# A change to a kernel

A Trainium2 kernel in Tile for eight cores. Each change is traced through the code before it is run; then its result is given, and at the end why.

## The inputs

From the reference program:

~~~python
D_MODEL = 1024
BATCH = 1
SEQ = 512
DEPTH = 2
CTX_LEN = 256
GRID_W = 64
MIX_W = D_MODEL
N_GROUPS = 4
GROUP_W = MIX_W // N_GROUPS
IN_W = 8 * GROUP_W
NA_HEADS = 4
NA_HEAD_DIM = GROUP_W // NA_HEADS
NA_ROWS = 8
NA_COLS = 16
CONV_K = 3
FOURIER_HEADS = 4
FOURIER_DIM = GROUP_W // FOURIER_HEADS
S5_CH = 16
S5_GROUPS = GROUP_W // S5_CH
S5_STATE = 64
PEER_HEADS = 8
PEER_KEYS = 128
PEER_EXPERTS = PEER_KEYS * PEER_KEYS
PEER_TOPK = 16
PEER_QDIM = 256
PEER_HALF = PEER_QDIM // 2
PEER_CHUNK = 128
N_MOD = 6
EPS = 1e-6
NEG = -1e30
kernel_name = "hybrid_natten_conv_fnet_s5_peer_dit"
_drawn_inputs = setup_float32
def setup_float32(seed: int = 0) -> dict:
    key = jax.random.key(0)
    ks = iter(jax.random.split(key, 40))
    f32 = jnp.float32
    def nrm(shape, s):
        return jax.random.normal(next(ks), shape, f32) * s
    D = D_MODEL
    n_idx = jnp.arange(S5_STATE, dtype=f32)
    return {
        "x": nrm((BATCH, SEQ, D), 1.0),
        "c": nrm((BATCH, D), 1.0),
        "ctx": nrm((BATCH, CTX_LEN, D), 1.0),
        "c_ctx": nrm((D,), 1.0),
        "ada_w": nrm((DEPTH, D, N_MOD * D), 0.5 * D ** -0.5),
        "ada_b": nrm((DEPTH, N_MOD * D), 0.02),
        "norm1_g": 1.0 + nrm((DEPTH, D), 0.02),
        "norm2_g": 1.0 + nrm((DEPTH, D), 0.02),
        "w_in": nrm((DEPTH, D, IN_W), D ** -0.5),
        "na_rpb": nrm((DEPTH, NA_HEADS, 2 * NA_ROWS - 1, 2 * NA_COLS - 1), 0.02),
        "conv_w": nrm((DEPTH, CONV_K, GROUP_W), CONV_K ** -0.5),
        "s5_a_re": -0.5 + nrm((DEPTH, 2, S5_GROUPS, S5_STATE), 0.01),
        "s5_a_im": math.pi * n_idx + nrm((DEPTH, 2, S5_GROUPS, S5_STATE), 0.01),
        "s5_b_re": nrm((DEPTH, 2, S5_GROUPS, S5_STATE, S5_CH), (2.0 * S5_CH) ** -0.5),
        "s5_b_im": nrm((DEPTH, 2, S5_GROUPS, S5_STATE, S5_CH), (2.0 * S5_CH) ** -0.5),
        "s5_c_re": nrm((DEPTH, 2, S5_GROUPS, S5_CH, S5_STATE), (2.0 * S5_STATE) ** -0.5),
        "s5_c_im": nrm((DEPTH, 2, S5_GROUPS, S5_CH, S5_STATE), (2.0 * S5_STATE) ** -0.5),
        "s5_log_dt": jax.random.uniform(next(ks), (DEPTH, 2, S5_GROUPS), f32,
                                        minval=math.log(1e-3), maxval=math.log(1e-1)),
        "s5_d": nrm((DEPTH, GROUP_W), 1.0),
        "s5_w_glu": nrm((DEPTH, GROUP_W, GROUP_W), GROUP_W ** -0.5),
        "grp_g": 1.0 + nrm((DEPTH, N_GROUPS, GROUP_W), 0.02),
        "w_out": nrm((DEPTH, MIX_W, D), MIX_W ** -0.5),
        "peer_wq": nrm((DEPTH, D, PEER_HEADS * PEER_QDIM), D ** -0.5),
        "peer_keys": nrm((DEPTH, PEER_HEADS, 2, PEER_KEYS, PEER_HALF), PEER_HALF ** -0.5),
        "peer_u": nrm((DEPTH, PEER_EXPERTS, D), D ** -0.5),
        "peer_v": nrm((DEPTH, PEER_EXPERTS, D), 1.0),
        "final_g": 1.0 + nrm((D,), 0.02),
    }
def setup_float32(seed=0):
    import zlib
    import numpy as np
    out = dict(_drawn_inputs(seed))
    spreads = {}
    factors = {}
    for name, (base, spread) in spreads.items():
        noise = np.random.default_rng([zlib.crc32(name.encode()), seed]).standard_normal(out[name].shape)
        drawn = base * np.exp(spread * noise) if base else spread * noise
        out[name] = __import__('jax').numpy.asarray(drawn.astype(out[name].dtype))
    for name, factor in factors.items():
        out[name] = (out[name] * factor).astype(out[name].dtype)
    return out
def setup_inputs():
    return {k: jnp.asarray(v).astype(jnp.bfloat16) for k, v in setup_float32(0).items()}
~~~

## The kernel

This version passes the check below. Parts that the changes do not touch are left out, as marked.

~~~python
import numpy as np
import ml_dtypes
import concourse.bass as bass
from concourse import mybir
BF = mybir.dt.bfloat16
F32 = mybir.dt.float32
FH = mybir.dt.float16
I32 = mybir.dt.int32
AF = mybir.ActivationFunctionType
OP = mybir.AluOpType
AX = mybir.AxisListType
GROUPS = [list(range(8))]
EPS = 1e-6
SEGS = [(0, 1, 16, 0), (1, 2, 8, 16), (2, 4, 5, 24), (4, 8, 3, 34), (8, 16, 1, 46)]
NCAND = 54
def input_shard_spec():
    ax = ("core_a", "core_b", "hbm")
    return {
        "ada_w": (None, None, ax),
        "ada_b": (None, ax),
        "peer_u": (None, ax, None),
        "peer_v": (None, ax, None),
    }
def _bf(a):
    return np.ascontiguousarray(a).astype(ml_dtypes.bfloat16)
def _consts():
    f8 = np.float64
# ... lines 28 to 81 left out
    io = np.broadcast_to(np.arange(128, dtype=np.int32)[None, :], (128, 128))
    return dict(cb128=_bf(cb128), sel=_bf(sel.reshape(32, 2048)), cs64=cs64.astype(np.float16), hc=hc.astype(np.float16),
                fc=np.ascontiguousarray(fc), gsel=_bf(gsel), io=np.ascontiguousarray(io).astype(np.int32))
def kernel(tc, ins, outs):
    with (
        tc.sbuf_pool(name="pers", bufs=1) as pers,
        tc.sbuf_pool(name="wts", bufs=1) as wts,
        tc.psum_pool(name="psum", bufs=1) as psum,
        tc.tile_pool(name="dram", bufs=1, space=bass.MemoryType.DRAM) as dpool,
    ):
        K(tc, ins, outs, pers, wts, psum, dpool).run()
class K:
    def __init__(self, tc, ins, outs, pers, wts, psum, dpool):
        self.tc, self.nc, self.ins, self.outs = tc, tc.nc, ins, outs
        self.pers, self.wts, self.psum, self.dpool = pers, wts, psum, dpool
    def mm2(self, shape=(128, 2, 512), dt=F32):
        return self.psum.tile(list(shape), dt, name="mm2", tag="mm2", bufs=2)
    def sm(self, shape, dt=F32):
        return self.psum.tile(list(shape), dt, name="sm", tag="sm", bufs=4)
    def bc(self, outt, inn, stream=None, **kw):
        red = "reduce" in kw
        with self.tc.collective(replica_groups=GROUPS, shared_outs=[outt], shared_ins=[inn] if red else [],
                                sems=1, stream=stream) as cc:
            (recv,) = cc.sems
            inc = cc.remote_dma_broadcast_einops(outt, inn, remote_sem=recv, **kw)
            cc.wait_inc(recv, inc, acquire=[outt], acquire_for_writing=[inn] if red else [])
    def fill(self, engs="av"):
        for e in engs:
            if self.fillers:
                self.fillers.pop(0)(self.nc.scalar.copy if e == "a" else self.nc.vector.tensor_copy)
    def gate(self, ap):
        self.ngate = getattr(self, "ngate", 0) + 1
        d = self.dpool.tile([1, ap.shape[-1]], ap.dtype, name=f"gate{self.ngate}")
        self.nc.sync.dma_start(out=d[:], in_=ap)
    def run(self):
        nc, ins, pers = self.nc, self.ins, self.pers
        self.pid = nc.partition_id()
        self.half = self.pid % 2
        self.hd = self.pid // 2
        E = mybir.EngineType
        eng = {E.PE, E.DVE, E.Activation, E.SP}
        self.fillers = []
        with self.tc.sbuf_pool(name="ph_a", bufs=1) as ph:
            with self.tc.manual_schedule(engines=eng):
                self.mods = [None, None]
                self.s5 = [None, None]
                self.bias = [None, None]
                self.win, self.wglu, self.diag = [None, None], [None, None], [None, None]
                self.load_consts(ph)
                self.prep0(ph)
                self.small_dma(0)
                self.ada(ph, 0)
                self.layer0_norm(ph)
                h2 = self.merge(ph, 0)
        with self.tc.sbuf_pool(name="ph_b", bufs=1) as ph:
            with self.tc.manual_schedule(engines=eng):
                self.peer(ph, 0, h2)
                self.next_norm(ph)
        with self.tc.sbuf_pool(name="ph_c", bufs=1) as ph:
            with self.tc.manual_schedule(engines=eng):
                self.gate(self.hT[0:1, 0, 0, 0:2])
                self.fill("avavav")
                self.load_wq_a(1)
                self.front(ph, 1)
                h2 = self.merge(ph, 1)
        with self.tc.sbuf_pool(name="ph_d", bufs=1) as ph:
            with self.tc.manual_schedule(engines=eng):
                self.peer(ph, 1, h2)
                self.final(ph)
    def load_consts(self, ph):
        nc, ins, pers, pid = self.nc, self.ins, self.pers, self.pid
        cst = _consts()
        dr = {k: nc.inline_tensor(v, name="c_" + k) for k, v in cst.items()}
        vrA = ph.tile([44, 128], BF, name="vrA")
        vrB = ph.tile([56, 128], BF, name="vrB")
        nc.vector.memset(vrB[:], 0.0)
        self.xt = []
        for i in range(6):
            t = self.wts.tile([128, 1024], BF, name="UT", tag="UT", bufs=21)
            src = ins["x"][0, 128 * i:128 * i + 128, :] if i < 4 else ins["ctx"][0, 128 * (i - 4):128 * (i - 4) + 128, :]
            self.xt.append((t, src))
        nc.sync.dma_start(out=vrA[0:8, :], in_=ins["c"][0, :].rearrange("(a b) -> a b", b=128))
        nc.sync.dma_start(out=vrA[8:16, :], in_=ins["c_ctx"][:].rearrange("(a b) -> a b", b=128))
        cb = pers.tile([128, 1024], BF, name="cb")
        nc.sync.dma_start(out=cb[:], in_=dr["cb128"][:, :])
        for i in range(2):
            nc.sync.dma_start(out=self.xt[i][0][:], in_=self.xt[i][1])
        nc.sync.dma_start(out=vrA[16:32, :], in_=ins["norm1_g"][:, :].rearrange("l (a b) -> (l a) b", b=128))
        nc.sync.dma_start(out=vrA[32:44, :], in_=ins["ada_b"][:, :].rearrange("l (a b) -> (l a) b", b=128))
        for i in range(2, 6):
# ... lines 172 to 181 left out
        idh = pers.tile([128, 128], FH, name="identh")
        nc.vector.tensor_copy(idh[:], self.ident)
        self.identh = idh[:]
        self.ones = pers.tile([128, 128], BF, name="ones")
        nc.vector.memset(self.ones[:], 1.0)
        self.epst = pers.tile([128, 1], F32, name="epst")
        nc.vector.memset(self.epst[:], EPS)
        pv = self.sm([128, 44], BF)
        nc.tensor.transpose(pv[:], vrA[:], self.ident[0:44, 0:44])
        self.vec = pers.tile([128, 100], F32, name="vec")
        nc.vector.tensor_copy(self.vec[:, 0:44], pv[:])
        def rows(lo, n, ap):
            nc.gpsimd.dma_start(out=vrB[lo - 44:lo - 44 + n, 0:ap.shape[-1]], in_=ap)
        fcst = pers.tile([128, 132], F32, name="fcst")
        gs = pers.tile([2, 128], BF, name="gsel")
        ld = pers.tile([2, 4], BF, name="ldt")
        rows(84, 4, ins["s5_a_re"][:, :, bass.ds(pid * 2, 2), :].rearrange("l d g p -> (l d) (g p)"))
        rows(88, 4, ins["s5_a_im"][:, :, bass.ds(pid * 2, 2), :].rearrange("l d g p -> (l d) (g p)"))
        with nc.allow_non_contiguous_dma("tiny"):
            nc.gpsimd.dma_start(out=ld[:], in_=ins["s5_log_dt"][:, :, bass.ds(pid * 2, 2)].rearrange("l d g -> g (l d)"))
        nc.gpsimd.dma_start(out=fcst[:], in_=dr["fc"][:, :])
        nc.gpsimd.dma_start(out=gs[:], in_=dr["gsel"][:, :])
        rows(44, 16, ins["norm2_g"][:, :].rearrange("l (a b) -> (l a) b", b=128))
        rows(60, 8, ins["final_g"][:].rearrange("(a b) -> a b", b=128))
# ... lines 206 to 208 left out
        crow = ph.tile([128, 128], BF, name="crow")
        for ri, nm in enumerate(("s5_c_re", "s5_c_im")):
            for li in range(2):
                for d in range(2):
                    lo = 64 * ri + 32 * li + 16 * d
                    (nc.gpsimd if li == 0 else nc.sync).dma_start(
                        out=crow[lo:lo + 16, :].rearrange("h (g p) -> h g p", g=2),
                        in_=ins[nm][li, d, bass.ds(pid * 2, 2), :, :].rearrange("g h p -> h g p"))
        self.brow = pers.tile([128, 2, 2, 2, 16], BF, name="brow")
        for ri, nm in enumerate(("s5_b_re", "s5_b_im")):
            nc.gpsimd.dma_start(out=self.brow[:, ri, :, :, :].rearrange("p l d h -> p (l d) h"),
                                in_=ins[nm][:, :, bass.ds(pid * 2, 2), :, :].rearrange("l d g p h -> (g p) (l d) h"))
        self.sel = pers.tile([32, 2, 8, 128], BF, name="sel")
        nc.sync.dma_start(out=self.sel[:].rearrange("p g s c -> p (g s c)"), in_=dr["sel"][:, :])
        self.cs64 = pers.tile([128, 128], FH, name="cs64")
        nc.sync.dma_start(out=self.cs64[:], in_=dr["cs64"][:, :])
        hcst = pers.tile([128, 2624], FH, name="hcst")
# ... lines 226 to 228 left out
        wmb = pers.tile([128, 64], BF, name="wmb")
        self.wm = wmb[:]
        nc.gpsimd.tensor_scalar(wmb[:], hcst[:, 2560:2624], 1.0e30, None, OP.mult)
        self.io = pers.tile([128, 128], I32, name="io")
        nc.sync.dma_start(out=self.io[:], in_=dr["io"][:, :])
# ... lines 234 to 236 left out
        self.itj = pers.tile([128, 128, 12], BF, name="itj")
        nc.gpsimd.iota(self.itj[:], [[1, 128], [0, 12]], base=0, channel_multiplier=0,
                       allow_small_or_imprecise_dtypes=True)
    def consts_b(self):
        nc, pers = self.nc, self.pers
        vrB, gs, ld, crow = self.cb_
        pv = self.sm([128, 56], BF)
        nc.tensor.transpose(pv[:], vrB[:], self.ident[0:56, 0:56])
        nc.vector.tensor_copy(self.vec[:, 44:100], pv[:])
        pl = self.sm([128, 4])
        nc.tensor.matmul(pl[:], lhsT=gs[:], rhs=ld[:], start=True, stop=True)
        self.dt = pers.tile([128, 4], F32, name="dt")
        nc.scalar.activation(self.dt[:], pl[:], AF.Exp)
        pc = self.sm([128, 128], BF)
        nc.tensor.transpose(pc[:], crow[:], self.ident)
        self.cvec = pers.tile([128, 2, 2, 2, 16], F32, name="cvec")
        nc.vector.tensor_copy(self.cvec[:].rearrange("p a b c d -> p (a b c d)"), pc[:])
    def load_ada(self, ph, li):
        ws = []
        for q in range(3):
            w = ph.tile([128, 8, 256], BF, name="adaw", tag="adaw", bufs=3)
            self.nc.sync.dma_start(
                out=w[:], in_=self.ins["ada_w"][li, :, 256 * q:256 * q + 256].rearrange("(k p) c -> p k c", p=128))
            ws.append(w)
        self.adaw[li] = ws
    def prep0(self, ph):
        nc, ins, pid = self.nc, self.ins, self.pid
        own = ph.tile([128, 1024], BF, name="own")
        nc.sync.dma_start(out=own[0:64, :], in_=ins["x"][0, bass.ds(pid * 64, 64), :])
        nc.sync.dma_start(out=own[64:96, :], in_=ins["ctx"][0, bass.ds(pid * 32, 32), :])
        self.xT = self.pers.tile([128, 8, 96], F32, name="xT")
        self.own = own
        self.ss0 = ph.tile([128, 6], F32, name="ss0")
        junk = self.wts.tile([128, 1024], BF, name="UT", tag="UT", bufs=21)
        for i in range(6):
            nc.scalar.activation(junk[:], self.xt[i][:], AF.Square, accum_out=self.ss0[:, i:i + 1])
        th = ph.tile([128, 16], F32, name="siluth")
        nc.scalar.activation(th[:], self.vec[:, 0:16], AF.Tanh, scale=0.5)
        nc.vector.tensor_scalar(th[:], th[:], 0.5, 0.5, OP.mult, OP.add)
        self.sil = self.pers.tile([128, 8, 2], FH, name="sil")
        nc.vector.tensor_tensor(self.sil[:].rearrange("p k s -> p s k"),
                                th[:].rearrange("p (s k) -> p s k", s=2),
                                self.vec[:, 0:16].rearrange("p (s k) -> p s k", s=2), OP.mult)
    def ring(self):
        return self.wts.tile([128, 8, 256], BF, name="ring", tag="ring", bufs=5)
    def ada(self, ph, li):
        nc, ins, pers = self.nc, self.ins, self.pers
        if li not in self.adaw:
            self.load_ada(ph, li)
        ws = self.adaw[li]
        ps = self.sm([128, 6, 2])
        for j in range(6):
            for k in range(8):
                nc.tensor.matmul(ps[:, j, :], lhsT=ws[j // 2][:, k, (j % 2) * 128:(j % 2) * 128 + 128],
                                 rhs=self.sil[:, k, :], start=(k == 0), stop=(k == 7))
        ms = ph.tile([128, 6, 2], F32, name=f"modsend{li}")
        nc.vector.tensor_tensor(ms[:], ps[:], self.vec[:, 32 + 6 * li:38 + 6 * li][:, :, None].to_broadcast([128, 6, 2]), OP.add)
        ma = pers.tile([128, 8, 6, 2], F32, name=f"modall{li}")
        self.bc(ma[:], ms[:], repeat="R p j s -> S p R j s")
        self.ma = getattr(self, "ma", {})
        self.ma[li] = ma
    def ada_recv(self, li):
        nc, ins, pers, ma = self.nc, self.ins, self.pers, self.ma[li]
        m = ma[:].rearrange("p r j s -> p (r j) s").rearrange("p (m k) s -> p m k s", m=6)
        es1 = pers.tile([128, 8, 2], F32, name=f"es1_{li}")
        es2 = pers.tile([128, 8, 2], F32, name=f"es2_{li}")
        for es, mi, vo in ((es1, 1, 16), (es2, 4, 44)):
            nc.vector.scalar_tensor_tensor(es[:], m[:, mi], 1.0,
                                           self.vec[:, vo + 8 * li:vo + 8 * li + 8][:, :, None].to_broadcast([128, 8, 2]),
                                           OP.add, OP.mult)
        self.mods[li] = dict(sh1=m[:, 0], es1=es1[:], g1=m[:, 2], sh2=m[:, 3], es2=es2[:], g2=m[:, 5])
    def layer0_norm(self, ph):
        nc = self.nc
        ss = self.ss0
        rstd = ph.tile([128, 6], F32, name="rstd0")
        self.tc.keep_in_program_order(nc.scalar.preload_act_table_set("natural_log_exp_and_others"))
        nc.scalar.activation(rstd[:], ss[:], AF.Ln, scale=1.0 / 1024, bias=self.epst[:, 0:1])
        nc.scalar.activation(rstd[:], rstd[:], AF.Exp, scale=-0.5)
        for i in range(6):
            nc.vector.tensor_scalar(self.xt[i][:], self.xt[i][:], rstd[:, i:i + 1], None, OP.mult)
        self.consts_b()
        self.s5tab(ph)
        self.ada_recv(0)
        self.gate(self.mods[0]["es1"][0:1, 0, :])
        self.load_keys(0)
        self.start_uv(0)
        self.load_wo(0)
        self.load_wq_a(0)
        hT = self.wts.tile([128, 8, 8, 96], FH, name="hall", tag="hall", bufs=1)
        self.hT = hT
        md = self.mods[0]
        for k in range(8):
            ps = self.sm([128, 768], BF)
            for i in range(6):
                nc.tensor.transpose(ps[:, 128 * i:128 * i + 128], self.xt[i][:, 128 * k:128 * k + 128], self.ident)
            nc.vector.tensor_scalar(hT[:, :, k, 0:64], ps[:, 0:512].rearrange("p (r t) -> p r t", t=64),
                                    md["es1"][:, k, 0:1], md["sh1"][:, k, 0:1], OP.mult, OP.add)
            nc.scalar.activation(hT[:, :, k, 64:96], ps[:, 512:768].rearrange("p (r t) -> p r t", t=32), AF.Identity,
                                 bias=md["sh1"][:, k, 1:2], scale=md["es1"][:, k, 1:2])
        self.small_post(0)
        self.s5mat_a(ph, 0, nc.vector)
        self.s5mat_b(ph, 0, nc.gpsimd)
        self.s5mm_a(ph, 0)
        self.front(ph, 0)
        ps = self.sm([128, 8, 96], BF)
        for k in range(8):
            nc.tensor.transpose(ps[:, k, :], self.own[0:96, 128 * k:128 * k + 128], self.ident[0:96, 0:96])
        nc.vector.tensor_copy(self.xT[:], ps[:])
    def win_dma(self, li):
        nc, ins, pid, hd = self.nc, self.ins, self.pid, self.hd
        w = self.wts.tile([128, 8, 384], BF, name="win", tag="win", bufs=1)
        wv = ins["w_in"][li, :, :].rearrange("(k p) c -> p k c", p=128)
        for src, n, off in ((pid * 32 + 768, 32, 256), (pid * 32 + 1024, 32, 288), (pid * 32 + 1280, 32, 320),
                            (pid * 32 + 1792, 32, 352), (hd * 64, 64, 0), (hd * 64 + 256, 64, 64),
                            (hd * 64 + 512, 64, 128), (hd * 64 + 1536, 64, 192)):
            nc.sync.dma_start(out=w[:, :, off:off + n], in_=wv[:, :, bass.ds(src, n)])
        self.win[li] = w
    def small_dma(self, li):
        nc, ins, pid, hd = self.nc, self.ins, self.pid, self.hd
        if li == 0:
            self.win_dma(0)
        pz = self.pers.tile([15, 128], BF, name=f"rpbz{li}")
        nc.vector.memset(pz[:], 0.0)
        nc.sync.dma_start(out=pz[:, 48:79], in_=ins["na_rpb"][li, bass.ds(hd, 1), :, :].rearrange("o a b -> (o a) b"))
        pd = self.dpool.tile([16, 128], BF, name=f"rpbd{li}")
        nc.sync.dma_start(out=pd[0:15, :], in_=pz[:])
        g = self.pers.tile([128, 2, 256], BF, name=f"wglu{li}")
        nc.sync.dma_start(out=g[:], in_=ins["s5_w_glu"][li, :, :].rearrange("(k p) c -> p k c", p=128))
        self.wglu[li] = g
        br = []
        for i in range(2):
            b = self.pers.tile([128, 8, 64], BF, name=f"brev{li}_{i}")
            for rr in range(4):
                base = 128 * (7 - 4 * i - rr) + 32
                src = pd[:, :].rearrange("a b -> (a b)")[bass.ds(base - 32 * self.half, 1)]
                src = bass.AP(tensor=src.tensor, offset=src.offset, ap=[[1, 32], [128, 8], [1, 64]])
                nc.sync.dma_start(out=b[32 * rr:32 * rr + 32, :, :], in_=src)
            br.append(b)
        self.bias[li] = br
    def small_post(self, li):
        nc = self.nc
        for i in range(2):
            b = self.bias[li][i]
            nc.gpsimd.tensor_tensor(b[:], self.wm[:, None, :].to_broadcast([128, 8, 64]), b[:], OP.add)
        dg = self.pers.tile([96, 3, 32], BF, name=f"diag{li}")
        for k in range(3):
            nc.vector.tensor_scalar(dg[64:96, k, :], self.ident[0:32, 0:32], self.vec[0:32, 94 + 3 * li + k:95 + 3 * li + k], None, OP.mult)
        self.diag[li] = dg
    def s5tab(self, ph):
        nc, pers = self.nc, self.pers
        V = nc.vector
        are = self.vec[:, 84:88]
        aim = self.vec[:, 88:92]
        dt = self.dt[:]
        uid = [0]
        big = ["t15a", "t15b", "t15c", "t15d", "zt"]
        def T(shape, d=F32, p=ph):
            uid[0] += 1
            if shape[-1] == 96:
                return p.tile(shape, d, name=f"s5t_{uid[0]}", tag=big.pop(0))
            return p.tile(shape, d, name=f"s5t_{uid[0]}")
        lam = T([128, 2, 4])
        V.tensor_tensor(lam[:, 0, :], are, dt, OP.mult)
        V.tensor_tensor(lam[:, 1, :], aim, dt, OP.mult)
        V.tensor_scalar(lam[:, 1, :], lam[:, 1, :], float(1.0 / (2 * np.pi)), None, OP.mult)
        n_ = 18
        sh = [128, 2, 2, n_]
        nt = self.ntab[:, None, :, :].to_broadcast(sh)
        l4 = lambda q: lam[:, q, :].rearrange("p (l d) -> p l d", l=2)[:, :, :, None].to_broadcast(sh)
        mag = T(sh)
        V.tensor_tensor(mag[:], nt, l4(0), OP.mult)
        nc.scalar.activation(mag[:], mag[:], AF.Exp)
        tw = float(2 * np.pi * (1 - 2e-7))
        fl = lambda x: x.rearrange("p a b c -> p (a b c)")
        def turns(turn, shape, pairs):
# ... lines 412 to 434 left out
        t8 = T(s8)
        k8 = T(s8, I32)
        f8 = T(s8)
        V.tensor_copy(k8[:], ph_[:, :, :, 16:17])
        V.tensor_copy(f8[:], k8[:])
        V.tensor_tensor(t8[:], ph_[:, :, :, 16:17], f8[:], OP.subtract)
        s96 = [128, 2, 2, 96]
        phc = T(s96)
        V.tensor_tensor(phc[:], self.ctab[:, None, None, :].to_broadcast(s96), t8[:].to_broadcast(s96), OP.mult)
        cosT = pers.tile(s96, F32, name="cosT")
        sinT = pers.tile(s96, F32, name="sinT")
        turns(phc[:], s96, (cosT[:], sinT[:]))
        V.tensor_tensor(pre[:], pre[:], mag[:], OP.mult)
        V.tensor_tensor(pim[:], pim[:], mag[:], OP.mult)
        dat0 = pers.tile([128, 2, 2, 2, 96], F32, name="dat0")
        for li in range(2):
            V.tensor_copy(dat0[:, li], mag[:, li, :, 16:17][:, :, :, None].to_broadcast([128, 2, 2, 96]))
        V.memset(dat0[:].rearrange("p l d r c -> p (l d r) c")[:, :, 0:1], 0.0)
        s4 = [128, 4]
        den = T(s4)
        tmp = T(s4)
        V.tensor_tensor(den[:], are, are, OP.mult)
        V.tensor_tensor(tmp[:], aim, aim, OP.mult)
        V.tensor_tensor(den[:], den[:], tmp[:], OP.add)
        V.reciprocal(den[:], den[:])
        nr = T(s4)
        v4_ = lambda x: x.rearrange("p l d n -> p (l d) n")
        V.tensor_scalar(nr[:], v4_(pre[:])[:, :, 17], -1.0, None, OP.add)
        wre = T(s4)
        wim = T(s4)
        ni = v4_(pim[:])[:, :, 17]
        V.tensor_tensor(wre[:], nr[:], are, OP.mult)
        V.tensor_tensor(tmp[:], ni, aim, OP.mult)
        V.tensor_tensor(wre[:], wre[:], tmp[:], OP.add)
        V.tensor_tensor(wre[:], wre[:], den[:], OP.mult)
        V.tensor_tensor(wim[:], ni, are, OP.mult)
        V.tensor_tensor(tmp[:], nr[:], aim, OP.mult)
        V.tensor_tensor(wim[:], wim[:], tmp[:], OP.subtract)
        V.tensor_tensor(wim[:], wim[:], den[:], OP.mult)
        s16 = [128, 4, 16]
        bre = self.brow[:, 0].rearrange("p l d h -> p (l d) h")
        bim = self.brow[:, 1].rearrange("p l d h -> p (l d) h")
        bbr = T(s16)
        bbi = T(s16)
        t16 = T(s16)
        wr_, wi_ = wre[:][:, :, None].to_broadcast(s16), wim[:][:, :, None].to_broadcast(s16)
        V.tensor_tensor(bbr[:], bre, wr_, OP.mult)
        V.tensor_tensor(t16[:], bim, wi_, OP.mult)
        V.tensor_tensor(bbr[:], bbr[:], t16[:], OP.subtract)
# ... lines 484 to 487 left out
    def s5mat_a(self, ph, li, E):
        nc, pers, tab = self.nc, self.pers, self.tab
        V = nc.vector
        pre, pim = tab["pre"][:, li], tab["pim"][:, li]
        bbr, bbi = tab["bbr"][:, 2 * li:2 * li + 2, :], tab["bbi"][:, 2 * li:2 * li + 2, :]
        def T(shape, nm, d=F32):
            if li == 0 and nm in ("s5mt", "s5mu"):
                return ph.tile(shape, d, name=nm, tag="pT", bufs=2)
            if li == 0 and nm == "s5mf":
                return ph.tile(shape, d, name=nm, tag="big3", bufs=1)
            nm = {"s5mt": "s5mv", "s5mu": "s5mw"}.get(nm, nm)
            return ph.tile(shape, d, name=nm, tag=nm if nm in ("s5mv", "s5mw", "s5mL", "s5mR") else nm + str(li))
        sh = [128, 2, 8, 16]
        tt = T(sh, "s5mt")
        tt2 = T(sh, "s5mu")
        L = T([128, 2, 2, 8, 16], "s5mL", FH)
        def P(x, lo):
            return x[:, :, lo:lo + 8][:, :, :, None].to_broadcast(sh)
        def B(x):
            return x[:, :, None, :].to_broadcast(sh)
        def comb(out, a, b, c, d, op):
            E.tensor_tensor(tt[:], a, b, OP.mult)
            E.tensor_tensor(tt2[:], c, d, OP.mult)
            E.tensor_tensor(out, tt[:], tt2[:], op)
        comb(L[:, :, 0], P(pre, 0), B(bbr), P(pim, 0), B(bbi), OP.subtract)
        comb(L[:, :, 1], P(pre, 0), B(bbi), P(pim, 0), B(bbr), OP.add)
        self.s5[li] = dict(L=L, cos=tab["cos"][:, li], sin=tab["sin"][:, li], dat0=tab["dat0"][:, li])
    def s5mat_b(self, ph, li, E):
        nc, pers, tab = self.nc, self.pers, self.tab
        V = nc.vector
        pre, pim = tab["pre"][:, li], tab["pim"][:, li]
        bbr, bbi = tab["bbr"][:, 2 * li:2 * li + 2, :], tab["bbi"][:, 2 * li:2 * li + 2, :]
        def T(shape, nm, d=F32):
            if li == 0 and nm in ("s5mv", "s5mw"):
                return ph.tile(shape, d, name=nm, tag="pT", bufs=2)
            if li == 0 and nm == "s5mf":
                return ph.tile(shape, d, name=nm, tag="big3", bufs=1)
            nm = {"s5mt": "s5mv", "s5mu": "s5mw"}.get(nm, nm)
            return ph.tile(shape, d, name=nm, tag=nm if nm in ("s5mv", "s5mw", "s5mL", "s5mR") else nm + str(li))
        sh = [128, 2, 8, 16]
        tt = T(sh, "s5mv")
        tt2 = T(sh, "s5mw")
        Rr = T([128, 2, 2, 8, 16], "s5mR", FH)
        Cs = pers.tile([128, 2, 2, 128], FH, name=f"Cs{li}")
        cre, cim = self.cvec[:, 0, li], self.cvec[:, 1, li]
        def P(x, lo):
            return x[:, :, lo:lo + 8][:, :, :, None].to_broadcast(sh)
        def B(x):
            return x[:, :, None, :].to_broadcast(sh)
        def comb(out, a, b, c, d, op):
            E.tensor_tensor(tt[:], a, b, OP.mult)
            E.tensor_tensor(tt2[:], c, d, OP.mult)
            E.tensor_tensor(out, tt[:], tt2[:], op)
        rf = T([128, 2, 2, 8, 16], "s5mf")
        comb(rf[:, :, 0], P(pre, 8), B(cre), P(pim, 8), B(cim), OP.subtract)
        comb(rf[:, :, 1], P(pre, 8), B(cim), P(pim, 8), B(cre), OP.add)
        E.tensor_copy(Rr[:, :, 0], rf[:, :, 0])
        E.tensor_scalar(Rr[:, :, 1], rf[:, :, 1], -1.0, None, OP.mult)
        a8r = pre[:, :, 16:17][:, :, :, None].to_broadcast(sh)
        a8i = pim[:, :, 16:17][:, :, :, None].to_broadcast(sh)
        cs4 = Cs[:].rearrange("p d r (t h) -> p d r t h", t=8)
        comb(cs4[:, :, 0], rf[:, :, 0], a8r, rf[:, :, 1], a8i, OP.subtract)
        comb(tt[:], rf[:, :, 1], a8r, rf[:, :, 0], a8i, OP.add)
        E.tensor_scalar(cs4[:, :, 1], tt[:], -1.0, None, OP.mult)
        self.s5[li].update(Rr=Rr, Cs=Cs)
    def s5mm_a(self, ph, li):
        nc, pers, s5 = self.nc, self.pers, self.s5[li]
        L = s5["L"]
        LT = pers.tile([128, 2, 2, 128], FH, name=f"LT{li}")
        ps = self.sm([128, 4, 128], FH)
        for q in range(4):
            nc.tensor.transpose(ps[:, q, :], L[:, q // 2, q % 2].rearrange("p s h -> p (s h)"), self.identh)
        nc.vector.tensor_copy(LT[:].rearrange("p d r c -> p (d r c)"), ps[:].rearrange("p q c -> p (q c)"))
        s5["LT"] = LT
    def s5mm_b(self, ph, li):
        nc, pers, s5 = self.nc, self.pers, self.s5[li]
        L, Rr = s5["L"], s5["Rr"]
        M = pers.tile([128, 2, 128], FH, name=f"M{li}")
        ms = ph.tile([128, 2, 2, 128], F32, name="s5ms", tag="s5ms")
# ... lines 567 to 573 left out
        for g in range(2):
            nc.scalar.copy(ms[:, g], pms[g][:])
        nc.gpsimd.tensor_tensor(ms[:], ms[:], self.maskfb[:, None, :, :].to_broadcast([128, 2, 2, 128]), OP.mult)
        nc.gpsimd.tensor_tensor(M[:], ms[:, :, 0, :], ms[:, :, 1, :], OP.add)
        s5["M"] = M
    def front(self, ph, li):
        nc, hT, win, s5 = self.nc, self.hT, self.win[li], self.s5[li]
        full = li == 0
        V, A = nc.vector, nc.scalar
# ... lines 583 to 585 left out
        def proj(lo, m):
            ps = self.mm2()
            for n in range(2):
                for k in range(8):
                    nc.tensor.matmul(ps[0:m, n, 0:384], lhsT=win[:, k, lo:lo + m], rhs=hT[:, 4 * n:4 * n + 4, k, :],
                                     start=(k == 0), stop=(k == 7))
            return ps
        nq = 3 if full else 2
        T = 96 if full else 64
        tA = 48 if full else 32
        sndA = ph.tile([128, 8, tA], FH, name="sndA")
        sndB = ph.tile([64, 8, T], BF, name="sndB")
        z = ph.tile([96, 771], BF, name="zcv")
        nc.gpsimd.memset(z[64:96, :], 0.0)
        H = ph.tile([128, 2, 2, 96], FH, name="s5H")
        nc.gpsimd.memset(H[:, 0, :, 0:1], 0.0)
        nc.gpsimd.memset(H[:, 1, :, 31:32], 0.0)
        ps = proj(256, 128)
        uF = ph.tile([32, 768], FH, name="uF", tag="t15a")
        A.copy(xv(uF[:, 256:768]), v4(ps, 96, 32)[:, :, :, 0:64])
        A.copy(cv(uF[:, 0:256]), v4(ps, 96, 32)[:, :, :, 64:96])
        c0 = ph.tile([32, 768], FH, name="cv0")
        c1 = ph.tile([96, 768], FH, name="cv1")
# ... lines 609 to 620 left out
        Ug = ph.tile([128, 2, 96], FH, name="Ug")
        V.tensor_copy(Ug[:], up[:])
        qs = ph.tile([64, 3, 128], FH, name="qs")
        kT = ph.tile([64, 768], FH, name="kT", tag="t15b")
# ... lines 625 to 637 left out
        b = ph.tile([128, 2, 2, 96], F32, name="s5b")
# ... lines 639 to 643 left out
        def scores(i):
            S = self.mm2((128, 1024))
            if i < 2:
                nc.tensor.matmul(S[:, 0:512], lhsT=qs[:, i, :], rhs=kT[:, 0:512], start=True, stop=False)
                nc.tensor.matmul(S[:, 0:512], lhsT=self.perm, rhs=self.bias[li][i][:].rearrange("p a b -> p (a b)"),
                                 start=False, stop=True)
            nc.tensor.matmul(S[:, 512:768], lhsT=qs[:, i, :], rhs=kT[:, 512:768], start=True, stop=True)
            return S
        def smax(i, S):
            lo = 0 if i < 2 else 512
            mx = ph.tile([128, 4], F32, name="mx", tag="mx", bufs=3)
            V.reduce_max(mx[:, 0:1], S[:, lo:768], axis=AX.X)
            V.tensor_scalar(mx[:, 1:2], mx[:, 0:1], -1.0, None, OP.mult)
            P = ph.tile([128, 768], FH, name="P", tag="P", bufs=2)
            A.activation(P[:, lo:768], S[:, lo:768], AF.Exp, bias=mx[:, 1:2], accum_out=mx[:, 2:3])
            return mx, P
        def pnorm(i, mx, P):
            lo = 0 if i < 2 else 512
            V.reciprocal(mx[:, 3:4], mx[:, 2:3])
            V.tensor_scalar(P[:, lo:768], P[:, lo:768], mx[:, 3:4], None, OP.mult)
            pt = self.sm([128, 6, 128], FH)
            for kt in range(lo // 128, 6):
                nc.tensor.transpose(pt[:, kt, :], P[:, 128 * kt:128 * kt + 128], self.identh)
            return pt
        def pev(i, pt, eng):
            k0 = 0 if i < 2 else 4
            pT = ph.tile([128, 6, 128], FH, name="pT", tag="pT", bufs=2)
            eng(pT[:, k0:6, :], pt[:, k0:6, :])
            return pT
        def pout(i, pT):
            k0 = 0 if i < 2 else 4
            for kt in range(k0, 6):
                nc.tensor.matmul(po[:, i, :], lhsT=vt[:, kt, :], rhs=pT[:, kt, :], start=(kt == k0), stop=(kt == 5))
# ... lines 677 to 684 left out
        vv = ph.tile([128, 2, 2, 96], F32, name="s5v")
        t1, t2, t3, t4 = (ph.tile([128, 2, 96], F32, name=f"s5t{q}") for q in range(4))
# ... lines 687 to 692 left out
        gg = ph.tile([128, 2, 2, 96], F32, name="s5g")
# ... lines 694 to 699 left out
        vF = ph.tile([64, 768], FH, name="vF", tag="t15c")
        A.copy(xv(vF[:, 0:512]), v4(pv, 0, 64)[:, :, :, 0:64])
        A.copy(cv(vF[:, 512:768]), v4(pv, 0, 64)[:, :, :, 64:96])
        zF = ph.tile([128, 768], FH, name="zF", tag="t15d")
# ... lines 704 to 709 left out
        vt = ph.tile([128, 6, 64], FH, name="vt")
# ... lines 711 to 725 left out
        Yg = ph.tile([128, 2, 96], FH, name="Yg")
        yps = []
        for g in range(2):
# ... lines 729 to 731 left out
            for d in range(2):
                for r in range(2):
                    nc.tensor.matmul(yp[:], lhsT=s5["Cs"][sl, d, r, :], rhs=H[sl, d, r, :],
                                     start=False, stop=(d == 1 and r == 1))
            yps.append(yp)
        for g in range(2):
            V.tensor_copy(Yg[:, g, :], yps[g][:])
        yo = ph.tile([32, 768], F32, name="s5y", tag="big3", bufs=1)
# ... lines 740 to 748 left out
        zt = ph.tile([128, 6, 128], FH, name="zt", tag="zt")
# ... lines 750 to 771 left out
        for t in range(4):
            for r in range(2):
                nc.tensor.matmul(fp[:, 0:256], lhsT=zt[:, 2 + t, 64 * r:64 * r + 64], rhs=self.dftx[:, t, r, :],
                                 start=(t == 0 and r == 0), stop=(t == 3 and r == 1))
        if full:
            for t in range(2):
                for r in range(2):
                    nc.tensor.matmul(fp[:, 256:384], lhsT=zt[:, t, 64 * r:64 * r + 64], rhs=self.dftc[:, t, r, :],
                                     start=(t == 0 and r == 0), stop=(t == 1 and r == 1))
        rA = ph.tile([128, 8, tA], FH, name="rA")
        rB = ph.tile([64, 8, T], BF, name="rB")
        self.bc(rB[:], sndB[:], rearrange="R p S t -> S p R t")
        po = self.sm([64, 3, 128])
        pout(0, pT0)
        if full:
            pt2 = pnorm(2, mx2, P2)
            pT2 = pev(2, pt2, V.tensor_copy)
        pout(1, pT1)
        if full:
            pout(2, pT2)
        A.copy(sndA[0:64, :, 0:32], po[:, 0:2, :].rearrange("p n (r t) -> p (n r) t", t=32))
        if full:
            A.copy(sndA[0:64, :, 32:48], po[:, 2, :].rearrange("p (r t) -> p r t", t=16))
        V.tensor_copy(sndA[64:128, :, 0:32], fp[:, 0:256].rearrange("p (r t) -> p r t", t=32))
        if full:
            V.tensor_copy(sndA[64:128, :, 32:48], fp[:, 256:384].rearrange("p (r t) -> p r t", t=16))
        self.bc(rA[:], sndA[:], rearrange="R p S t -> S p R t")
        self.rA, self.rB = rA, rB
        if full:
            self.win_dma(1)
            self.load_ada(ph, 1)
            self.small_dma(1)
            self.s5mat_a(ph, 1, nc.gpsimd)
            self.s5mat_b(ph, 1, nc.gpsimd)
    def rms_bc(self, ph, sq, pairs, n, T, div, tag):
        nc = self.nc
        ss = self.sm([128, n, T])
        for i, ks in enumerate(pairs):
            for j, k in enumerate(ks):
                nc.tensor.matmul(ss[:, i, :], lhsT=self.ones[:], rhs=sq[:, k, 0:T], start=(j == 0), stop=(j == len(ks) - 1))
        rs = ph.tile([128, n, T], F32, name="rs_" + tag)
        nc.scalar.activation(rs[:], ss[:], AF.Ln, scale=1.0 / div, bias=self.epst[:, 0:1])
        nc.scalar.activation(rs[:], rs[:], AF.Exp, scale=-0.5)
        return rs
    def parts(self, full):
        return ((0, 0, 64), (1, 64, 96)) if full else ((0, 0, 64),)
    def load_wo(self, li):
        nc, ins, wts = self.nc, self.ins, self.wts
        self.wo = []
        for q in range(4):
            w = self.ring()
            nc.sync.dma_start(out=w[:], in_=ins["w_out"][li, :, 256 * q:256 * q + 256].rearrange("(k p) c -> p k c", p=128))
            self.wo.append(w)
    def vq(self):
        return self.wts.tile([128, 4096], BF, name="VQ", tag="VQ", bufs=2)
    def load_wq_a(self, li):
        nc, ins = self.nc, self.ins
        self.wq = []
        for h in range(2):
            w = self.vq()[:].rearrange("p (k c) -> p k c", k=8)
            nc.sync.dma_start(out=w, in_=ins["peer_wq"][li, :, 512 * h:512 * h + 512].rearrange("(k p) c -> p k c", p=128))
            self.wq += [w[:, :, 0:256], w[:, :, 256:512]]
    def load_wq_b(self, li):
        nc, ins = self.nc, self.ins
        for h in range(4, 8):
            w = self.ring()
            nc.sync.dma_start(out=w[:], in_=ins["peer_wq"][li, :, 256 * h:256 * h + 256].rearrange("(k p) c -> p k c", p=128))
            self.wq.append(w[:])
    def load_keys(self, li):
        nc, ins, wts = self.nc, self.ins, self.wts
        kt = wts.tile([128, 16, 128], BF, name="keysT", tag="keysT", bufs=1)
        kr = self.ring()[:].rearrange("p a b -> p (a b)").rearrange("p (a b) -> p a b", a=16)
        nc.sync.dma_start(out=kr, in_=ins["peer_keys"][li, :, :, :, :].rearrange("h z n c -> n (h z) c"))
        def one(q, ev):
            ps = self.sm([128, 8, 128], BF)
            for m in range(8):
                nc.tensor.transpose(ps[:, m, :], kr[:, 8 * q + m, :], self.ident)
            ev(kt[:, 8 * q:8 * q + 8, :], ps[:])
        self.keysT = kt
        self.fillers += [lambda ev: one(0, ev), lambda ev: one(1, ev)]
    def start_uv(self, li):
# ... lines 853 to 855 left out
        def dma(j):
            u = wts.tile([128, 1024], BF, name="UT", tag="UT", bufs=21)
            nc.sync.dma_start(out=u[:], in_=ins["peer_u"][li, 128 * j:128 * j + 128, :])
            us[j] = u
        def one(j, ev):
            u = us[j]
            ps = self.sm([128, 8, 128], BF)
            for k in range(8):
                nc.tensor.transpose(ps[:, k, :], u[:, 128 * k:128 * k + 128], self.ident)
            ut = wts.tile([128, 8, 128], BF, name="UT", tag="UT", bufs=21)
            ev(ut[:], ps[:])
            self.UT.append(ut)
            if j + ahead < 16:
                dma(j + ahead)
# ... lines 870 to 874 left out
    def merge(self, ph, li):
        nc, md, xT, rA, rB = self.nc, self.mods[li], self.xT, self.rA, self.rB
        V, A = nc.vector, nc.scalar
        full = li == 0
        T = 96 if full else 64
        yT = ph.tile([128, 8, T], FH, name="yT", tag="t15a")
        gT = ph.tile([128, 2, T], FH, name="gT")
# ... lines 882 to 893 left out
        th = ph.tile([128, 2, T], F32, name="glth")
# ... lines 895 to 906 left out
        sq = ph.tile([128, 8, T], BF, name="sqy", tag="t15b")
        A.activation(sq[:], yT[:], AF.Square)
        rs = self.rms_bc(ph, sq, [(0, 1), (2, 3), (4, 5), (6, 7)], 4, T, 256.0, "y")
        yn = ph.tile([128, 8, T], FH, name="yn", tag="t15c")
# ... lines 911 to 913 left out
        sq = ph.tile([128, 8, T], BF, name="sqx", tag="t15d")
        xe = ph.tile([128, 8, T], F32, name="xe", tag="big3", bufs=1)
# ... lines 916 to 939 left out
        h2 = self.pers.tile([128, 8, 96], FH, name="h2s", tag="h2s", bufs=1)
        self.normtail(ph, ss, xe, T, full, md["sh2"], h2)
        self.ha = self.wts.tile([128, 8, 8, T], FH, name="hall", tag="hall", bufs=1)
# ... lines 943 to 948 left out
        else:
            h2c = self.pers.tile([128, 8, T], FH, name="h2c")
            V.tensor_copy(h2c[:], h2[:, :, 0:T])
            h2 = h2c
            self.bc(self.ha[:], h2[:], repeat="R p k t -> S p R k t")
        return h2
    def normtail(self, ph, ss, xe, T, full, sh, dst):
        V, A = self.nc.vector, self.nc.scalar
        rs = ph.tile([128, 1, T], F32, name="rs_x")
        A.activation(rs[:], ss[:], AF.Ln, scale=1.0 / 1024, bias=self.epst[:, 0:1])
        A.activation(rs[:], rs[:], AF.Exp, scale=-0.5)
        V.tensor_tensor(xe[:], xe[:], rs[:, 0:1, :].to_broadcast([128, 8, T]), OP.mult)
        for s, a, b in self.parts(full):
            V.tensor_tensor(dst[:, :, a:b], xe[:, :, a:b], sh[:, :, s:s + 1].to_broadcast([128, 8, b - a]), OP.add)
    def next_norm(self, ph):
        hs = self.pers.tile([128, 8, 96], FH, name="h2s", tag="h2s", bufs=1)
        ss, xe = self.nstate
        self.normtail(ph, ss, xe, 96, True, self.mods[1]["sh1"], hs)
        self.hT = self.wts.tile([128, 8, 8, 96], FH, name="hall", tag="hall", bufs=1)
        self.bc(self.hT[:], hs[:], repeat="R p k t -> S p R k t")
    def vload(self, li, q):
        v = self.vq()[:].rearrange("p (j c) -> p j c", j=16)
        self.nc.sync.dma_start(out=v, in_=self.ins["peer_v"][li, :, 256 * q:256 * q + 256].rearrange("(j p) c -> p j c", p=128))
        self.V.append(v)
    def topk(self, ph, li, h2):
        nc = self.nc
        V, A = nc.vector, nc.scalar
        full = li == 0
        T = 96 if full else 64
        R, HH = (96, 8) if full else (128, 4)
        qT = ph.tile([128, 16, T], FH, name="qT")
        sr = ph.tile([R, 128], F32, name="sr")
        P = ph.tile([R, HH, 2, 16], F32, name="Ptop")
        def proj(q):
            ps = self.sm([128, 4, T])
            for m in range(4):
                w = self.wq[2 * q + m // 2]
                for k in range(8):
                    nc.tensor.matmul(ps[:, m, :], lhsT=w[:, k, (m % 2) * 128:(m % 2) * 128 + 128], rhs=h2[:, k, 0:T],
                                     start=(k == 0), stop=(k == 7))
            A.copy(qT[:, 4 * q:4 * q + 4, :], ps[:])
        def tops(s_, m0):
            sp = ph.tile([R, 4, 128], F32, name="sp", tag="sp", bufs=2)
            V.scalar_tensor_tensor(sp[:].bitcast(I32), s_[:].bitcast(I32), -128,
                                   self.io[0:R, None, :].to_broadcast([R, 4, 128]), OP.bitwise_and, OP.bitwise_or)
            for m in range(4):
                p = P[:, (m0 + m) // 2, m % 2, :]
                V.max(p[:, 0:8], sp[:, m, :])
                V.match_replace(sr[:], p[:, 0:8], sp[:, m, :], -3.0e38)
                V.max(p[:, 8:16], sr[:])
        def score(s_, lo, m, qm):
            nc.tensor.matmul(s_[lo:lo + T, m, :], lhsT=qT[:, qm, :], rhs=self.keysT[:, qm, :], start=True, stop=True)
# ... lines 1001 to 1017 left out
        I1 = ph.tile([R, HH, 16], I32, name="I1")
        I2 = ph.tile([R, HH, 16], I32, name="I2")
        V.tensor_scalar(I1[:], Pi[:, :, 0, :], 127, 7, OP.bitwise_and, OP.logical_shift_left)
        V.tensor_scalar(I2[:], Pi[:, :, 1, :], 127, None, OP.bitwise_and)
        p3 = ph.tile([R, HH, 2, 1], F32, name="p3")
        V.tensor_scalar(p3[:], P[:, :, :, 3:4], -5.1e-4, None, OP.add)
        V.tensor_tensor(P[:], P[:], p3[:].to_broadcast([R, HH, 2, 16]), OP.subtract)
        cand = ph.tile([R, HH, NCAND], F32, name="cand")
        cidx = ph.tile([R, HH, NCAND], I32, name="cidx")
# ... lines 1027 to 1036 left out
        T16 = ph.tile([R, HH, 16], F32, name="T16")
# ... lines 1038 to 1041 left out
        NS = HH * 16
        tr = ph.tile([R, 3, NS], FH, name="tr")
        ex = ph.tile([R, HH, 16], F32, name="ex")
        V.tensor_tensor(ex[:], T16[:], T16[:, :, 0:1].to_broadcast([R, HH, 16]), OP.subtract)
        ji = ph.tile([R, 2, NS], I32, name="ji")
# ... lines 1047 to 1051 left out
    def topk_exp(self, ph):
        ex = self.tk[4]
        self.nc.scalar.activation(ex[:], ex[:], AF.Exp)
        self.tc.keep_in_program_order(self.nc.scalar.preload_act_table_set("gelu_apprx_tanh_and_others"))
    def topk_fin(self, ph):
        nc, V = self.nc, self.nc.vector
        R, HH, NS, T, ex, tr = self.tk
        sm_ = ph.tile([R, HH], F32, name="smx")
        V.reduce_sum(sm_[:], ex[:], axis=AX.X)
        V.reciprocal(sm_[:], sm_[:])
        V.tensor_tensor(tr[:, 0, :].rearrange("p (h k) -> p h k", h=HH), ex[:], sm_[:, :, None].to_broadcast([R, HH, 16]), OP.mult)
        tp = self.sm([NS, 3, R], FH)
        for q in range(3):
            nc.tensor.transpose(tp[:, q, :], tr[:, q, :], self.identh[0:R, 0:R])
        sd = ph.tile([128, 3, T], FH, name="sd")
# ... lines 1067 to 1072 left out
    def peer(self, ph, li, h2):
        nc, md, xT = self.nc, self.mods[li], self.xT
        V, A = nc.vector, nc.scalar
        full = li == 0
        T = 96 if full else 64
        TC = T // 4
        ha = self.ha
        self.topk(ph, li, h2)
        self.V = []
# ... lines 1082 to 1085 left out
        G = ph.tile([128, 4, 8, 16, TC], FH, name="G", tag="G")
        TS = TC // 2
        gsb = {}
        def onehot(half):
            ch, hf = half // 2, half % 2
            if hf == 0:
                gsb[ch] = ph.tile([128, 8, 16, TC], FH, name="gs", tag="gs", bufs=2)
# ... lines 1093 to 1096 left out
            a2 = ph.tile(sh, FH, name="oh2", tag="oh2", bufs=2)
            a1 = ph.tile(sh, FH, name="oh1", tag="oh1", bufs=2)
# ... lines 1099 to 1110 left out
        def gmul(j, c0, c1):
            n = c1 - c0
            av = act[j][:].rearrange("p r (c t) -> p c r t", c=4)[:, c0:c1]
            V.tensor_tensor(av, av, G[:, c0:c1, :, j, :], OP.mult)
# ... lines 1115 to 1119 left out
        for j in range(16):
# ... lines 1121 to 1129 left out
            aj = self.wts.tile([128, 8, T], BF, name="UT", tag="UT", bufs=21)
# ... lines 1131 to 1143 left out
        sq = ph.tile([128, 8, T], BF, name="oh1", tag="oh1", bufs=2)
        xe = ph.tile([128, 8, T], F32, name="oh1", tag="oh1", bufs=2) if full else None
# ... lines 1146 to 1163 left out
        for q in range(4):
            rsend = ph.tile([128, 8, 2, T], BF, name="rsend", tag="gs", bufs=2)
# ... lines 1166 to 1179 left out
            ro = ph.tile([128, 8, 2, T], BF, name="oh2", tag="oh2", bufs=2)
            self.bc(ro[:], rsend[:], rearrange="R p S k t -> S p R k t")
            ros[q] = ro
            if q == 0 and full:
                self.load_wo(1)
                self.load_keys(1)
            if q < 2:
                self.vload(li, q + 2)
            if q == 1 and full:
                self.start_uv(1)
        finish(3)
        self.nstate = (ss, xe)
    def final(self, ph):
        nc, xT = self.nc, self.xT
        V, A = nc.vector, nc.scalar
        ss, _ = self.nstate
        rs = ph.tile([128, 1, 64], F32, name="rs_f")
        A.activation(rs[:], ss[:], AF.Ln, scale=1.0 / 1024, bias=self.epst[:, 0:1])
        A.activation(rs[:], rs[:], AF.Exp, scale=-0.5)
        yf = ph.tile([128, 8, 64], BF, name="yf")
        ov = self.outs[0][0, :, :].rearrange("(r p) c -> p r c", p=64)
        obs, oas = [], []
        for hf in range(2):
            for k in range(4 * hf, 4 * hf + 4):
                V.scalar_tensor_tensor(yf[:, k, :], xT[:, k, 0:64], self.vec[:, 60 + k:61 + k], rs[:, 0, :], OP.mult, OP.mult)
            ps = self.sm([64, 4, 128], BF)
            for k in range(4):
                nc.tensor.transpose(ps[:, k, :], yf[:, 4 * hf + k, :], self.ident)
            ob = ph.tile([64, 512], BF, name=f"ob{hf}")
            (A.copy if hf else V.tensor_copy)(ob[:], ps[:].rearrange("p k c -> p (k c)"))
            oa = ph.tile([64, 8, 512], BF, name="oa", tag="gs", bufs=2)
            self.bc(oa[:], ob[:], repeat="R p c -> S p R c")
            oas.append(oa)
        for hf in range(2):
            nc.sync.dma_start(out=ov[:, :, 512 * hf:512 * hf + 512], in_=oas[hf][:])
~~~

## The check

Each version is built for the chip and then run in the instruction-level simulator with its race detector on. The run must end, and the outputs must be finite and agree with the reference within bounds. A version can fail by a data race, a semaphore race, a deadlock, NaN or inf, wrong values, a read of memory that it has not written, or a refusal by the build. The simulator fills memory that was never written with NaN and refuses most reads of bytes that still belong to an earlier tile. Tile gives a tile its slot at its first write; tiles of one tag take their slots in the order in which the code first writes them, while other ready work may be reordered; a deadlock over slots is found when the kernel is built.

## Change 1, to the kernel above

~~~diff
--- before.py
+++ after.py
@@ -109,6 +109,11 @@
         for e in engs:
             if self.fillers:
                 self.fillers.pop(0)(self.nc.scalar.copy if e == "a" else self.nc.vector.tensor_copy)
+    def last_pool(self):
+        for i in reversed(self.nc.cur_bb.bb.instructions):
+            if i.engine == mybir.EngineType.Pool and type(i).__name__.startswith("InstRemoteDMABroadcast"):
+                return i
+        raise ValueError("no broadcast traced")
     def gate(self, ap):
         self.ngate = getattr(self, "ngate", 0) + 1
         d = self.dpool.tile([1, ap.shape[-1]], ap.dtype, name=f"gate{self.ngate}")
@@ -121,7 +126,7 @@
         E = mybir.EngineType
         eng = {E.PE, E.DVE, E.Activation, E.SP}
         self.fillers = []
-        with self.tc.sbuf_pool(name="ph_a", bufs=1) as ph:
+        with self.tc.sbuf_pool(name="ph_a", bufs=1, reuse_waits="tile") as ph:
             with self.tc.manual_schedule(engines=eng):
                 self.mods = [None, None]
                 self.s5 = [None, None]
@@ -133,18 +138,18 @@
                 self.ada(ph, 0)
                 self.layer0_norm(ph)
                 h2 = self.merge(ph, 0)
-        with self.tc.sbuf_pool(name="ph_b", bufs=1) as ph:
+        with self.tc.sbuf_pool(name="ph_b", bufs=1, reuse_waits="tile") as ph:
             with self.tc.manual_schedule(engines=eng):
                 self.peer(ph, 0, h2)
                 self.next_norm(ph)
-        with self.tc.sbuf_pool(name="ph_c", bufs=1) as ph:
+        with self.tc.sbuf_pool(name="ph_c", bufs=1, reuse_waits="tile") as ph:
             with self.tc.manual_schedule(engines=eng):
                 self.gate(self.hT[0:1, 0, 0, 0:2])
                 self.fill("avavav")
                 self.load_wq_a(1)
                 self.front(ph, 1)
                 h2 = self.merge(ph, 1)
-        with self.tc.sbuf_pool(name="ph_d", bufs=1) as ph:
+        with self.tc.sbuf_pool(name="ph_d", bufs=1, reuse_waits="tile") as ph:
             with self.tc.manual_schedule(engines=eng):
                 self.peer(ph, 1, h2)
                 self.final(ph)
@@ -289,7 +294,7 @@
             for k in range(8):
                 nc.tensor.matmul(ps[:, j, :], lhsT=ws[j // 2][:, k, (j % 2) * 128:(j % 2) * 128 + 128],
                                  rhs=self.sil[:, k, :], start=(k == 0), stop=(k == 7))
-        ms = ph.tile([128, 6, 2], F32, name=f"modsend{li}")
+        ms = pers.tile([128, 6, 2], F32, name=f"modsend{li}")
         nc.vector.tensor_tensor(ms[:], ps[:], self.vec[:, 32 + 6 * li:38 + 6 * li][:, :, None].to_broadcast([128, 6, 2]), OP.add)
         ma = pers.tile([128, 8, 6, 2], F32, name=f"modall{li}")
         self.bc(ma[:], ms[:], repeat="R p j s -> S p R j s")
@@ -315,7 +320,6 @@
         for i in range(6):
             nc.vector.tensor_scalar(self.xt[i][:], self.xt[i][:], rstd[:, i:i + 1], None, OP.mult)
         self.consts_b()
-        self.s5tab(ph)
         self.ada_recv(0)
         self.gate(self.mods[0]["es1"][0:1, 0, :])
         self.load_keys(0)
@@ -333,6 +337,7 @@
                                     md["es1"][:, k, 0:1], md["sh1"][:, k, 0:1], OP.mult, OP.add)
             nc.scalar.activation(hT[:, :, k, 64:96], ps[:, 512:768].rearrange("p (r t) -> p r t", t=32), AF.Identity,
                                  bias=md["sh1"][:, k, 1:2], scale=md["es1"][:, k, 1:2])
+        self.s5tab(ph)
         self.small_post(0)
         self.s5mat_a(ph, 0, nc.vector)
         self.s5mat_b(ph, 0, nc.gpsimd)
@@ -384,7 +389,7 @@
         self.diag[li] = dg
     def s5tab(self, ph):
         nc, pers = self.nc, self.pers
-        V = nc.vector
+        V = nc.gpsimd
         are = self.vec[:, 84:88]
         aim = self.vec[:, 88:92]
         dt = self.dt[:]
@@ -456,7 +461,7 @@
         V.tensor_tensor(den[:], are, are, OP.mult)
         V.tensor_tensor(tmp[:], aim, aim, OP.mult)
         V.tensor_tensor(den[:], den[:], tmp[:], OP.add)
-        V.reciprocal(den[:], den[:])
+        nc.vector.reciprocal(den[:], den[:])
         nr = T(s4)
         v4_ = lambda x: x.rearrange("p l d n -> p (l d) n")
         V.tensor_scalar(nr[:], v4_(pre[:])[:, :, 17], -1.0, None, OP.add)
@@ -801,8 +806,9 @@
             self.win_dma(1)
             self.load_ada(ph, 1)
             self.small_dma(1)
-            self.s5mat_a(ph, 1, nc.gpsimd)
-            self.s5mat_b(ph, 1, nc.gpsimd)
+            with self.tc.issue_after(self.last_pool()):
+                self.s5mat_a(ph, 1, nc.gpsimd)
+                self.s5mat_b(ph, 1, nc.gpsimd)
     def rms_bc(self, ph, sq, pairs, n, T, div, tag):
         nc = self.nc
         ss = self.sm([128, n, T])
~~~

### Trace

1. The diff, hunk by hunk.
 - `last_pool` is added: it scans `nc.cur_bb.bb.instructions` backwards for a Pool instruction whose class name starts with `InstRemoteDMABroadcast`.
 - `reuse_waits="tile"` is put on pools ph_a, ph_b, ph_c and ph_d.
 - `modsend{li}`, [128,6,2] F32, moves from `ph` to `pers`.
 - `self.s5tab(ph)` moves from just after `consts_b()` to after the eight-trip `hT` loop.
 - In `s5tab`, `V` becomes `nc.gpsimd`; tags t15a to t15d and zt, plus `dat0`, are written from there.
 - `reciprocal` of `den` is pinned to `nc.vector`.
 - `s5mat_a(1)` and `s5mat_b(1)` are traced inside `issue_after(self.last_pool())`.

2. `last_pool`. Could it find nothing and raise? It is called once, in `front(ph, 0)` under `if full`. Before it, `ada` has called `bc` for `ma`, and front has called `bc` for `rB` and then `rA`, each through `cc.remote_dma_broadcast_einops`. If those are traced on Pool under that class name, the backward scan stops at the `rA` broadcast. The class name and the block's contents belong to the builder and are not printed; the verdict does not rest on guessing them.

3. The NoSync edge. Can it close a cycle? The `rA` broadcast needs `sndA`, which needs `po` and `fp`, made from layer-0 operands: `kT`, `P`, `zt`. The layer-1 matrices write `s5mL`, `s5mR`, `s5mv`, `s5mw`, `s5mf1` and `Cs1`. No printed line feeding `sndA` reads any of these, so the edge runs from earlier to later only. Slots next: `s5mL` and `s5mR` have one slot each, and the layer-0 `L` and `Rr` are released by `s5mm_a(0)` and `s5mm_b`. `s5mm_a(0)` is called before `front(0)`; the `s5mm_b` call is in a left-out part, and it must come where `M` is needed for layer 0. Neither waits on layer-1 matrices. `s5mv` is written by `tt` in `s5mat_a(1)`, then by `tt` in `s5mat_b(1)`: two tiles, one slot, both on Pool in code order. No cycle.

4. The edge gives order but no wait. Does any data dependency rest on it? The inputs `pre`, `pim`, `bbr`, `bbi` and `cvec` are tiles with tracked writers, so their semaphores remain. The edge only keeps the matrix work from going ahead of the broadcast on Pool.

5. `modsend`. The producer is `nc.vector.tensor_tensor(ms[:], ps[:], ...)` and the reader is the broadcast `inn`. The shape is unchanged at 6*2*4 = 48 bytes a partition, and the names for li 0 and 1 differ, so two persistent tiles of 64 padded bytes cost about 128 bytes. No rewrite of either can meet the send.

6. Moving `s5tab`. Who reads its results inside the stretch it jumped over? That stretch is `ada_recv(0)` (reads `ma` and `vec` columns 16 to 23, 44 to 51), the gate on `es1`, `load_keys`, `start_uv`, `load_wo`, `load_wq_a`, and the `hT` loop (reads `xt`, `md`, `ident`). Nothing printed there reads `self.tab`, `cosT` or `dat0`. Parts of `start_uv` are left out, but its printed tiles are `UT` and `sm`. The first reader is `s5mat_a(ph, 0, nc.vector)`, still after the new call. The inputs `vec[:, 84:92]` and `dt` come from `consts_b`, still before it.

7. Does the move swap first writes within a tag? t15a goes from the table tile to `uF` in front and then to `yT` in merge; t15b to `kT`, t15c to `vF`, t15d to `zF`, zt to `zt`. All these are written after `s5tab` in both places. The jumped stretch's printed tiles are ring, UT, VQ, keysT, hall and sm, none from this set. The `big` list holds five names for five pops; the count of 96-wide tiles is unchanged.

8. GpSimd legality. Does any new Pool operand lie in PSUM? `lam`, `mag`, `ph_`, `t8`, `k8`, `f8`, `phc`, `den`, `nr`, `wre`, `wim`, `bbr`, `bbi` and `t16` come from `T`, that is SBUF; `cosT`, `sinT` and `dat0` are `pers`; `brow`, `vec` and `dt` are SBUF. The Trainium skill (PSUM) bars GpSimd from PSUM, and no printed operand is there. The printed ops are `tensor_tensor`, `tensor_scalar`, `tensor_copy` and `memset`, kinds the kernel already issues on Pool. Lines 412 to 434 and 484 to 487, with the body of `turns`, are left out.

9. Does the F32 to I32 copy to `k8` change values on Pool? `t8 = ph_ - f8` differs by a whole turn if the conversion rounds differently, and `ctab` multiples pass through `turns` again. With whole-number multipliers a whole turn leaves the angle unchanged. `ctab`'s contents and the range reduction in `turns` are unseen, and the Trainium skill does not say that the two engines convert differently.

10. Cross-engine chain around `den`: Pool writes `den`, VectorE takes the reciprocal in place, Pool reads it in `wre`. These are tracked accesses to one tile. The hand-ordered DVE queue stalls at the reciprocal until Pool's three ops end; those need only `vec`. Pool's wait on `mag` needs `nc.scalar.activation(mag...)`, traced after the `hT` Identity ops, which need `ma` and transposes, not the tables. `ma` needs its broadcast on Pool, traced earlier and dependent on `ms`, not on the tables. The wait graph runs one way.

11. The Trainium skill (GPSIMD engine) warns that back-to-back Pool instructions are not ordered when a different core wrote the partitions read. Every printed `s5tab` op reads and writes the same partition range 0 to 127, so each core meets only its own 16; tile semaphores cover the rest.

12. `reuse_waits="tile"`. Could ph_b write bytes that a ph_a remote send still reads? `sndA` and `sndB` are not in `shared_ins` for a `rearrange`. Per-tile release of a sent tile is already exercised by `rsend`: four trips over `gs` with two slots, so trip 2 takes trip 0's slot and must wait on that tile's accessors, the broadcast among them. Receivers such as `rA`, `rB` and `ro` are named in `shared_outs` and acquired by `wait_inc`, so a peer's write is gated on the new tile being ready.

13. Weighing. No printed line gives a certain fault. The riskiest access is a ph_b tile written over `sndA`, `rA` or the Pool-written tables under per-tile waits; the tracked accessors and `shared_outs` close it. What is left is a build refusal in unseen Pool ops of `s5tab` or `turns`, or a race from the new reuse mode. A pass is the likelier result.

Verdict before the run: it passes the check (chance of passing: 73 in 100).

### Result

The version passed the check.

## Why change 1 passed

A near version read memory that it had not written, or went out of bounds:

~~~text
concourse.bass_interp.WorkerFailure: Worker process crashed during simulation: 1 (exit code 1), 2 (exit code 1), 3 (exit code 1), 4 (exit code 1), 5 (exit code 1), 6 (exit code 1), 7 (exit code 1), 8 (exit code 1)
Worker 1 raised RuntimeError: Attempt to read data for sbuf tensor vec_152 (id: 21) accessed memory that's uninitialized
(The other workers' errors are in this exception's `raised`, and on stderr.)
~~~

From that version to this one:

~~~diff
--- before.py
+++ after.py
@@ -320,4 +320,5 @@
         for i in range(6):
             nc.vector.tensor_scalar(self.xt[i][:], self.xt[i][:], rstd[:, i:i + 1], None, OP.mult)
+        self.consts_b()
         self.ada_recv(0)
         self.gate(self.mods[0]["es1"][0:1, 0, :])
@@ -337,5 +338,4 @@
             nc.scalar.activation(hT[:, :, k, 64:96], ps[:, 512:768].rearrange("p (r t) -> p r t", t=32), AF.Identity,
                                  bias=md["sh1"][:, k, 1:2], scale=md["es1"][:, k, 1:2])
-        self.consts_b()
         self.s5tab(ph)
         self.small_post(0)
~~~

The easiest place to break was the order of `consts_b()` against the readers of `vec`. Columns 44 to 99 get their only printed write in `consts_b`: `nc.vector.tensor_copy(self.vec[:, 44:100], pv[:])`. `ada_recv(0)` reads columns 44 to 51 for `es2` (`vo` is 44), and `s5tab` reads 84 to 91. The change moves only `self.s5tab(ph)` below the `hT` loop and leaves `self.consts_b()` ahead of `self.ada_recv(0)`, so both readers follow the write.

The near version had `consts_b()` after the loop as well. Its `es2` instruction then read columns that had no earlier writer in the code, so there was no dependency to wait on, and the run stopped at `vec_152` with "accessed memory that's uninitialized". The message names the tensor, not the instruction; in the stretch that `consts_b()` was moved over, the `es2` read is the only printed read of columns 44 to 99, since `es1` uses columns 16 to 23, already filled from `vrA`. The deciding rule comes from the message and the code: a read traced before its only write finds unwritten bytes.

The other changes held in this run: the printed table operands on GpSimd are SBUF tiles, `den` goes to VectorE and back through tracked accesses, and the layer-1 matrices feed nothing that the `rA` broadcast needs.

On a chip. No chip run of this version is shown, and a pass in the simulator leaves that open.

The trace in hindsight. The forecast was right, and step 6 decided it: it lists `vec` columns 16 to 23 and 44 to 51 for `ada_recv(0)` and places `consts_b` before the moved call. It checks 44 to 51 against the moved tables rather than saying outright that `consts_b` fills them. Two steps need correction, though neither changes the verdict. Step 7's list of the jumped stretch's printed tiles leaves out `es1_0`, `es2_0` and the gate's DRAM tile; none of them shares a tag with the set it checks. Step 12 is wrong to let `wait_inc` gate the peer's write that it counts: it only announces a count, and this core's later reads and writes of the acquired buffer wait for it, so a gate on that write has to come from the collective's `shared_outs`. Step 2 left the broadcast's class name to the builder; the build shows `last_pool` found one. Steps 8 and 9 rested partly on the left-out lines of `s5tab` and `turns`; the pass settles, for the simulator, that those operations are accepted on GpSimd and the values stay in bounds. Step 12 leaned on inferred behaviour of `reuse_waits="tile"`; no race was reported here.

To carry over. When a block of setup work is moved later, list the column ranges of each shared tile that it writes and check that every reader left ahead of it uses only ranges written earlier.
